# A change to a kernel

A Trainium2 kernel in raw Bass. Each change is traced through the code before it is run; then its result is given, and at the end why.

## The inputs

From the reference program:

~~~python
D_MODEL = 1024
BATCH = 1
SEQ = 256
DEPTH = 2
CHUNK = 64
D_MIX = D_MODEL
D_SSM = D_MIX // 2
SSM_GROUP_DIM = 16
SSM_GROUPS = D_SSM // SSM_GROUP_DIM
SSM_STATE = 64
D_ATTN = D_MIX - D_SSM
HEAD_DIM = 64
N_HEADS = D_ATTN // HEAD_DIM
N_KV_HEADS = 2
GQA_GROUP = N_HEADS // N_KV_HEADS
WINDOW = 128
WINDOW_CHUNKS = WINDOW // CHUNK
D_IN = D_SSM + D_ATTN + 2 * N_KV_HEADS * HEAD_DIM
D_FF = 2816
N_EXPERTS = 8
TOP_K = 2
D_FF_EXPERT = 3584
MOE_BLOCK = 128
N_DENSE = (DEPTH + 1) // 2
N_MOE = DEPTH // 2
RMS_EPS = 1e-6
NEG_INF = -1e30
kernel_name = "hybrid_s5_swa_sink_moe_adaln_trunk"
~~~

The reference program's inputs, by name, type and shape:

~~~text
x: float32 [1, 256, 1024]
c: float32 [1, 1024]
norm_mix_g: float32 [2, 1024]
norm_ffn_g: float32 [2, 1024]
w_ada: float32 [2, 1024, 6144]
b_ada: float32 [2, 6144]
w_in: float32 [2, 1024, 1280]
ssm_lam_re: float32 [2, 32, 64]
ssm_lam_im: float32 [2, 32, 64]
ssm_b_re: float32 [2, 32, 64, 16]
ssm_b_im: float32 [2, 32, 64, 16]
ssm_c_re: float32 [2, 32, 16, 64]
ssm_c_im: float32 [2, 32, 16, 64]
ssm_d: float32 [2, 512]
ssm_log_step: float32 [2, 32]
ssm_w_glu: float32 [2, 512, 512]
attn_sinks: float32 [2, 8]
out_norm_ssm_g: float32 [2, 512]
out_norm_attn_g: float32 [2, 512]
w_out: float32 [2, 1024, 1024]
ffn_w_gate: float32 [1, 1024, 2816]
ffn_w_up: float32 [1, 1024, 2816]
ffn_w_down: float32 [1, 2816, 1024]
moe_w_router: float32 [1, 1024, 8]
moe_w_gate: float32 [1, 8, 1024, 3584]
moe_w_up: float32 [1, 8, 1024, 3584]
moe_w_down: float32 [1, 8, 3584, 1024]
final_norm_g: float32 [1024]
~~~

## The kernel

This version passes the check below. Parts that the changes do not touch are left out, as marked.

~~~python
import math
from contextlib import ExitStack
import concourse.bass as bass
from concourse import mybir
F32 = mybir.dt.float32
F32R = mybir.dt.float32r
I32 = mybir.dt.int32
ALU = mybir.AluOpType
ACT = mybir.ActivationFunctionType
AX = mybir.AxisListType.X
P = 128
D = 1024
KC = D // P
T = 256
TT = T // P
DEPTH = 2
D_SSM, GROUP, STATE = 512, 16, 64
UT = D_SSM // P
PAIRS = (D_SSM // GROUP) * STATE // P
GT = P // GROUP
HD, HEADS, KVH = 64, 8, 2
HPK = HEADS // KVH
CH = 64
NCH = T // CH
D_FF = 2816
FT = D_FF // P
E, F_E = 8, 3584
FE_T = F_E // P
FG = F_E // 512
# ... lines 30 to 34 left out
TWO_PI_MID = math.floor((2 * math.pi - TWO_PI_HI) * 2 ** 21) / 2 ** 21
# ... lines 36 to 43 stand in the diff
                  ("log_step", PAIRS), ("d_skip", UT), ("g_ssm", UT), ("g_attn", UT), ("sinks", HEADS)):
# ... lines 45 to 53 left out
SH_M, SC_M, G_M, SH_F, SC_F, G_F = range(6)
def build(nc, x, small, prm, bc, cst, w_ada, b_ada, w_in, w_glu, w_out, w_gate, w_up, w_down,
          moe_gate, moe_up, moe_down, final_g, out):
    with ExitStack() as ctx:
        sem = lambda name: ctx.enter_context(nc.semaphore(name))
        at = [(nc.sbuf_base + 63) // 64 * 64]
        def place(name, shape, dt=F32, offset=None):
            size = 4
            for n in shape[1:]:
                size *= n
            if offset is None:
                offset = at[0]
                at[0] += (size + 63) // 64 * 64
            return nc.alloc_sbuf_tensor_at(name, shape, dt, offset=offset)
        def region(nbytes):
            start = at[0]
            at[0] += nbytes
            return start
        ring = place("ring", [P, SLOTS, 2048])
        r_split = region(4 * 8192)
        r_tab = region(32768)
        r_blk = region(32768)
        xs = place("xs", [P, TT, D])
        xn = place("xn", [P, TT, D])
        r_hT = region(8192)
        hT = place("hT", [P, KC, T], offset=r_hT)
        gate_m = place("gate_m", [P, D])
        gate_f = place("gate_f", [P, D])
        k_st = place("k_st", [P, N_CST])
# ... lines 83 to 89 stand in the diff
        rstd = place("rstd", [P, TT])
# ... lines 91 to 103 left out
        kz = place("kz", [P, KVH, T], offset=r_split + 16384)
# ... lines 105 to 107 left out
        st_re = place("st_re", [P, 2, T], offset=r_split + 24576)
        st_im = place("st_im", [P, 2, T], offset=r_split + 26624)
# ... lines 110 to 116 stand in the diff
        b_im = place("b_im", [P, PAIRS, P], offset=r_blk + 8192)
        c_re = place("c_re", [P, PAIRS, P], offset=r_blk + 16384)
# ... lines 119 to 121 left out
        z_im = [z[:, 2 * b + 1, :].rearrange("p (q n) -> p q n", q=2) for b in range(2)]
# ... lines 123 to 131 stand in the diff
        hg = place("hg", [P, KC, P], offset=r_tab + 43008)
        hg_hi = place("hg_hi", [P, KC, P], F32R, offset=r_tab + 47104)
        hg_lo = place("hg_lo", [P, KC, P], F32R, offset=r_tab + 51200)
        y_sb = place("y_sb", [P, D], offset=r_tab + 55296)
# ... lines 136 to 142 stand in the diff
        idx_f = place("idx_f", [P, TT, 8])
# ... lines 144 to 150 left out
        over_f = place("over_f", [P, 1])
# ... lines 152 to 157 stand in the diff
        def par(l, name):
            a, b = PRM[name]
            return prms[:, l, a:b]
        ident, ones = const("ident"), const("ones")
# ... lines 162 to 164 left out
        w_router = smalls[:, KC:KC + KC * E].rearrange("p (k e) -> p k e", e=E)
        loaded = [sem(f"slot{i}_loaded") for i in range(SLOTS)]
# ... lines 167 to 173 stand in the diff
        projected, proj_out = sem("projected"), sem("proj_out")
        sv_step, sv_angle, sv_trig, sv_ready = (sem(n) for n in ("sv_step", "sv_angle", "sv_trig", "sv_ready"))
        table0, table1 = sem("table0"), sem("table1")
        matrices, bu_psum, bu_used, scanned, rotated = (
            sem(n) for n in ("matrices", "bu_psum", "bu_used", "scanned", "rotated"))
        y_psum, y_skip, y_gelu = sem("y_psum"), sem("y_skip"), sem("y_gelu")
        glu_psum, glu_sig, ssm_sq, attn_sq, ss_psum = (
            sem(n) for n in ("glu_psum", "glu_sig", "ssm_sq", "attn_sq", "ss_psum"))
        kz_zero = sem("kz_zero")
# ... lines 183 to 190 stand in the diff
        e_silu, e_prod, e_turned, eT_high, eT_ready = (
            sem(n) for n in ("e_silu", "e_prod", "e_turned", "eT_high", "eT_ready"))
        sel_made, sel_turned, selT_ready, gathered, hg_mod, hg_high, hg_ready = (
            sem(n) for n in ("sel_made", "sel_turned", "selT_ready", "gathered", "hg_mod", "hg_high", "hg_ready"))
        y_out, scattered, added = sem("y_out"), sem("scattered"), sem("added")
# ... lines 196 to 199 left out
            def link(ins):
                done[0] += 1
                ins.then_inc(s, 1)
                eng.wait_ge(s, done[0])
            return link
# ... lines 205 to 221 stand in the diff
            for j in range(8):
                if j in (0, 2, 4):
# ... lines 224 to 252 stand in the diff
        block = ctx.enter_context(nc.Block())
        @block.sync
        def _(sp):
            sp.dma_start(smalls[:], small).then_inc(small_in, 16)
            sp.dma_start(prms[:], prm).then_inc(small_in, 16)
            sp.dma_start(k_st[:], cst).then_inc(small_in, 16)
            sp.dma_start(xs[:], x[0].rearrange("(t p) d -> p t d", p=P)).then_inc(x_in, 16)
            def load(n):
                src, shape, _ = stream[n]
# ... lines 262 to 267 left out
            def load_job(job, expert, first=False):
                def expert_cols(w, k0, kn, c0, cn):
                    return w[bass.ds(expert, 1)].rearrange("a (k p) n -> p (a k) n", p=P)[:, k0:k0 + kn, c0:c0 + cn]
                for k in range(PER_JOB):
                    if k < 4 * FG:
                        w = (moe_gate, moe_up)[k // 2 % 2][0]
                        src, shape = expert_cols(w, 4 * (k % 2), 4, 512 * (k // 4), 512), (4, 512)
                    else:
                        src, shape = expert_cols(moe_down[0], 2 * (k - 4 * FG), 2, 0, D), (2, D)
# ... lines 277 to 283 stand in the diff
                load_job(job, job)
            sp.wait_ge(routed, 1)
# ... lines 286 to 294 left out
        def make_table(eng, ops, l, link, ready):
            ops.memset(cos_t[:, :, 0:1], 1.0)
            link(ops.memset(sin_t[:, :, 0:1], 0.0))
            for m in range(8):
                n = 1 << m
                wide = lambda v: v[:, m, l, :].unsqueeze(2).to_broadcast([P, PAIRS, n])
# ... lines 301 to 307 stand in the diff
                ops.tensor_tensor(s1, s0, cl, ALU.mult)
                link(ops.tensor_tensor(tt, c0, sl, ALU.mult))
# ... lines 310 to 315 left out
        def _(pool):
# ... lines 317 to 323 stand in the diff
            def make_matrices(l):
# ... lines 325 to 327 left out
                if l:
                    pool.wait_ge(down_psum, FT // 2)
# ... lines 330 to 352 left out
            def turn_back(l, j):
# ... lines 354 to 366 left out
                nc.gpsimd.tensor_tensor(st_im[:], st_im[:], st_t[:], ALU.add).then_inc(rotated, 1)
            load_params(0)
            load_gate(gate_m, b_ada[0, G_M * D:(G_M + 1) * D], gbias_in)
            load_gate(gate_f, b_ada[0, G_F * D:(G_F + 1) * D], gbias_in)
            nc.gpsimd.memset(kz[:], 0.0).then_inc(kz_zero, 1)
# ... lines 372 to 387 stand in the diff
            pool.wait_ge(x_updated, 3)
            load_gate(gate_m, final_g, fg_in)
        @block.scalar
        def _(act):
            link = chain(act, act_step)
# ... lines 393 to 398 stand in the diff
                A(rstd[:], rstd[:], ACT.Sqrt).then_inc(deviation, 1)
            def modulate(n):
                which = n % 2
                act.wait_ge((mod_mix, mod_ffn)[which], n // 2 + 1)
                act.wait_ge(turned, 4 * (n + 1))
# ... lines 404 to 415 left out
            for l in range(DEPTH):
# ... lines 417 to 422 left out
                def gelu(u):
                    act.wait_ge(y_skip, 4 * l + u + 1)
                    A(yT[:, u, :], yT[:, u, :], ACT.Gelu_apprx_tanh).then_inc(y_gelu, 1)
                for j in range(8):
                    act.wait_ge(projected, 12 * l + 5 + j)
                    bank = ps[:, 7, 0:T]
                    if j < 4:
                        nc.scalar.mul(qT[:, j, :], bank, HD ** -0.5).then_inc(proj_out, 1)
                    elif j == 4:
                        act.wait_ge(kz_zero, 1)
                        link(nc.scalar.copy(kz[0:HD, 0, :], ps[0:HD, 7, 0:T]))
                        nc.scalar.copy(kz[HD:P, 1, :], ps[HD:P, 7, 0:T]).then_inc(proj_out, 1)
                    else:
                        nc.scalar.copy(vt[:, j - 5, :], ps[:, 7, 0:P]).then_inc(proj_out, 1)
# ... lines 437 to 453 left out
                A(head_rs[:], head_ss[:], ACT.Sqrt).then_inc(head_dev, 1)
# ... lines 455 to 465 stand in the diff
            more = act.value_load(over[0:1, 0:1], min_val=0, max_val=1)
            def gathered_high(job):
# ... lines 468 to 474 stand in the diff
            gathered_high(0)
            def act_job(job):
# ... lines 477 to 484 stand in the diff
                        act.wait_ge(sel_turned, job + 1)
# ... lines 486 to 492 stand in the diff
                    if (k - 10) % 4 == 0 and 0 <= g < FG:
# ... lines 494 to 508 left out
        def _(dve):
            link = chain(dve, dve_step)
            V = nc.vector
            TTo, TS, STT = V.tensor_tensor, V.tensor_scalar, V.scalar_tensor_tensor
            def norm(n):
# ... lines 514 to 517 left out
                if n < 4:
                    link(TS(xn[:, 0, :], xs[:, 0, :], rstd[:, 0:1], None, ALU.mult))
                    TS(xn[:, 1, :], xs[:, 1, :], rstd[:, 1:2], None, ALU.mult).then_inc(normed, 1)
                else:
# ... lines 522 to 534 stand in the diff
            def modulate(n):
                which = n % 2
                dve.wait_ge(turned, 4 * n + 2)
                for kc in range(4):
                    TS(hT[:, kc, :], ps[:, 2 + kc // 2, 256 * (kc % 2):256 * (kc % 2) + 256],
                       mod_a[:, which, kc:kc + 1], mod_s[:, which, kc:kc + 1], ALU.mult, ALU.add).then_inc(hT_dve, 1)
# ... lines 541 to 580 left out
            V.tensor_copy(c_wide[:], c_act[:].unsqueeze(2).to_broadcast([P, KC, P])).then_inc(c_spread, 1)
            norm(0)
            state_scalars()
            make_table(dve, V, 0, link, table0)
            for l in range(DEPTH):
# ... lines 586 to 592 stand in the diff
                def skip(u):
                    dve.wait_ge(y_psum, 8 * l + 2 * u + 2)
# ... lines 595 to 605 stand in the diff
                    cs, sn = cos_t[:, 2 * j:2 * j + 2, :], sin_t[:, 2 * j:2 * j + 2, :]
# ... lines 607 to 617 left out
                    for q in range(2):
                        decay = sv["dec"][:, l, 2 * j + q:2 * j + q + 1].to_broadcast([P, T])
# ... lines 620 to 634 stand in the diff
                V.tensor_copy(sc[HD:P, 0], banks(HD, P, 2))
                V.tensor_copy(sc[0:HD, 0, :, 0:CH], banks(0, HD, 2)[:, :, 0:CH])
# ... lines 637 to 678 left out
                for n in range(2):
                    dve.wait_ge(out_psum, 4 * l + 2 * n + 2)
                    for t in range(TT):
                        s_bank, a_bank = (2 + t, 4 + t) if n == 0 else (6 + t, t)
                        part = slice(512 * n, 512 * n + 512)
# ... lines 684 to 690 left out
                ins.then_inc(x_updated, 1)
# ... lines 692 to 703 stand in the diff
                            part = slice(512 * n, 512 * n + 512)
                            link(TTo(resid[:, n, :], ps[:, bank, :], gate_f[:, part], ALU.mult))
# ... lines 706 to 757 left out
            def add_products(job):
                dve.wait_ge(scattered, job + 1)
                dve.wait_ge(added, 4 * job)
                for t in range(TT):
                    for h in range(2):
                        part = slice(512 * h, 512 * h + 512)
                        STT(acc[:, t, part], ps[:, (4, 5, 1, 3)[2 * t + h], :], gate_of[:, t, bass.ds(job, 1)],
                            acc[:, t, part], ALU.mult, ALU.add).then_inc(added, 1)
            choose(0)
            gathered_mod(0)
            gathered_low(0)
# ... lines 769 to 777 stand in the diff
                    if (k - 5) % 4 == 0 and 0 <= g < FG:
# ... lines 779 to 781 left out
                    if (k - 10) % 4 == 0 and 0 <= g < FG:
                        dve.wait_ge(eT_high, FG * job + g + 1)
                        hi = eT_hi[:, 4 * g:4 * g + 4, :].rearrange("p f n -> p (f n)").bitcast(F32)
# ... lines 785 to 800 left out
            with dve.Else():
# ... lines 802 to 808 stand in the diff
            ins.then_inc(x_updated, 1)
            norm(4)
# ... lines 811 to 836 stand in the diff
                    for t in range(TT):
                        c0 = 256 * (kc % 2) + P * t
                        ins = nc.tensor.transpose(ps[:, 2 + kc // 2, c0:c0 + P], xn[:, t, P * kc:P * kc + P], ident)
# ... lines 840 to 849 stand in the diff
                turn(2 * l)
                pe.wait_ge(hT_dve, 8 * l + 4)
                pe.wait_ge(hT_act, 8 * l + 4)
# ... lines 853 to 868 left out
                def read_out(j):
# ... lines 870 to 872 left out
                    for q in range(2):
                        for mat, st in ((c_re, st_re), (c_im, st_im)):
                            first = j % 2 == 0 and q == 0 and mat is c_re
# ... lines 876 to 880 left out
                for j in range(8):
# ... lines 882 to 885 left out
                    else:
                        w = chunk(pe, at_in[l, 4])
                        for kc in range(KC):
# ... lines 889 to 900 stand in the diff
                pe.wait_ge(proj_out, 12 * (l + 1))
# ... lines 902 to 944 left out
# ... lines 945 to 951 stand in the diff
                    for t in range(TT):
                        bank = ((2, 4), (6, 0))[n // 2][n % 2] + t
# ... lines 954 to 956 left out
                    ins.then_inc(out_psum, 1)
                turn(2 * l + 1)
# ... lines 959 to 977 stand in the diff
                            for h in range(2):
                                for k in range(2):
                                    f = 2 * n + k
# ... lines 981 to 986 stand in the diff
                            start=(kc == 0), stop=(kc == KC - 1))
# ... lines 988 to 992 left out
            M(ps[:, 7, 2 * E:3 * E], ones, chosen[:, 0, 0:E], start=True, stop=False)
# ... lines 994 to 1000 stand in the diff
# ... lines 1001 to 1012 left out
# ... lines 1013 to 1020 stand in the diff
                        if half == 0 and which == 0 and g == 1:
# ... lines 1022 to 1045 stand in the diff
                        pe.wait_ge(sel_made, TT * (job + 1))
# ... lines 1047 to 1072 left out
def kernel(x, c, norm_mix_g, norm_ffn_g, w_ada, b_ada, w_in, ssm_lam_re, ssm_lam_im,
# ... lines 1074 to 1080 left out
    cols = lambda v: np.asarray(v).reshape(-1, P).T
# ... lines 1082 to 1109 left out
    for name, a in (("x", x), ("small", small), ("prm", prm), ("bc", bc), ("cst", cst), ("w_ada", w_ada),
# ... lines 1111 to 1114 left out
        args.append(nc.dram_tensor(name + "_dram", arrays[name + "_dram"].shape, F32, kind="ExternalInput").ap())
    args.append(nc.dram_tensor("out_dram", (1, T, D), F32, kind="ExternalOutput").ap())
# ... lines 1117 to 1119 left out
~~~

## The check

Each version is built for the chip and then run in the instruction-level simulator with its race detector on. The run must end, and the outputs must be finite and agree with the reference within bounds. A version can fail by a data race, a semaphore race, a deadlock, NaN or inf, wrong values, a read of memory that it has not written, or a refusal by the build. The simulator fills memory that was never written with NaN and refuses most reads of bytes that still belong to an earlier tile.

## Change 1, to the kernel above

~~~diff
--- before.py
+++ after.py
@@ -36,8 +36,10 @@
 TWO_PI_LO = 2 * math.pi - TWO_PI_HI - TWO_PI_MID
 ROUND = 1.5 * 2.0 ** 23
 SLOTS = 7
-SPLITS = 2
+UNIT = 1024
+SPLITS = 4
 PER_JOB = 4 * FG + FE_T // 2
+UPJ = 2 * PER_JOB
 PRM = {}
 _at = 0
 for _name, _n in (("b_ada", 48), ("g_mix", 8), ("g_ffn", 8), ("lam_re", PAIRS), ("lam_im", PAIRS),
@@ -83,7 +85,10 @@
         prms = place("prms", [P, DEPTH, N_PRM])
         smalls = place("smalls", [P, KC + KC * E])
         c_act = place("c_act", [P, KC])
-        c_wide = place("c_wide", [P, KC, P])
+        r_wide = region(4096)
+        c_wide = place("c_wide", [P, KC, P], offset=r_wide)
+        gate_f1 = place("gate_f1", [P, D], offset=r_wide)
+        mod_raw = place("mod_raw", [P, 6 * KC])
         mod_a = place("mod_a", [P, 2, KC])
         mod_s = place("mod_s", [P, 2, KC])
         sq_sum = place("sq_sum", [P, TT])
@@ -110,7 +115,7 @@
         st_t = place("st_t", [P, 2, T], offset=r_split + 28672)
         bcs = place("bcs", [P, 4, 256], offset=r_split + 24576)
         resid = place("resid", [P, 2, 512], offset=r_split + 20480)
-        tab_t = place("tab_t", [P, PAIRS, P], offset=r_split)
+        tab_t = [place("tab_t0", [P, PAIRS, P], offset=r_split), xn[:].rearrange("p t (q n) -> p (t q) n", n=P)]
         cos_t = place("cos_t", [P, PAIRS, T], offset=r_tab)
         sin_t = place("sin_t", [P, PAIRS, T], offset=r_tab + 16384)
         b_re = place("b_re", [P, PAIRS, P], offset=r_blk)
@@ -123,9 +128,11 @@
         sc = xn[:, :, :].rearrange("p t (h n) -> p t h n", h=HEADS)
         pT = place("pT", [P, TT, HEADS, P], offset=r_hT)
         a_T = place("a_T", [P, FT, T], offset=r_blk)
-        sil = place("sil", [P, 2, T], offset=r_blk + FT * T * 4)
-        w_hi = [place(f"w_hi{i}", [P, 2048], F32R, offset=r_split + 16384 * i) for i in range(SPLITS)]
-        w_lo = [place(f"w_lo{i}", [P, 2048], F32R, offset=r_split + 16384 * i + 8192) for i in range(SPLITS)]
+        hT_hi = place("hT_hi", [P, KC, T], F32R, offset=r_blk + FT * T * 4)
+        hT_lo = place("hT_lo", [P, KC, T], F32R, offset=r_hT)
+        sil = place("sil", [P, 2 * T], offset=r_blk + FT * T * 4 + 8192)
+        w_hi = [place(f"w_hi{i}", [P, UNIT], F32R, offset=r_split + 8192 * i) for i in range(SPLITS)]
+        w_lo = [place(f"w_lo{i}", [P, UNIT], F32R, offset=r_split + 8192 * i + 4096) for i in range(SPLITS)]
         e_act = place("e_act", [P, F_E], offset=r_tab)
         eT_hi = place("eT_hi", [P, FE_T, P], F32R, offset=r_tab + 14336)
         eT_lo = place("eT_lo", [P, FE_T, P], F32R, offset=r_tab + 28672)
@@ -136,7 +143,10 @@
         e_sil = place("e_sil", [P, 512], offset=r_tab + 59392)
         sel = place("sel", [P, TT, CAP], offset=r_tab + 61440)
         selT = place("selT", [P, TT, P], offset=r_tab + 62464)
-        acc = place("acc", [P, TT, D])
+        r_acc = region(8192)
+        acc = place("acc", [P, TT, D], offset=r_acc)
+        mod_acc = place("mod_acc", [P, 2, 512], offset=r_acc)
+        mod_diag = place("mod_diag", [P, 4, P], offset=r_acc + 4096)
         lg = place("lg", [P, TT, E])
         top = place("top", [P, TT, 8])
         idx = place("idx", [P, TT, 8], mybir.dt.uint32)
@@ -152,6 +162,8 @@
         over = place("over", [P, 1], I32)
         assert at[0] <= nc.sbuf_usable_end, at[0]
         ps = ctx.enter_context(nc.psum_tensor("ps", [P, 8, 512], F32))
+        def mod_bank(m):
+            return m % 2 if m < 10 + GG - 1 else 2 + m % 2
         def const(name):
             a, b = CST[name]
             return k_st[:, a:b]
@@ -167,7 +179,8 @@
         small_in, x_in, bc_in, gbias_in, fg_in, stored = (
             sem(n) for n in ("small_in", "x_in", "bc_in", "gbias_in", "fg_in", "stored"))
         c_silu, c_spread = sem("c_silu"), sem("c_spread")
-        mod_psum, mod_mix, mod_ffn, gates = sem("mod_psum"), sem("mod_mix"), sem("mod_ffn"), sem("gates")
+        mod_psum, mod_taken, mod_summed, mod_mix, mod_ffn = (
+            sem(n) for n in ("mod_psum", "mod_taken", "mod_summed", "mod_mix", "mod_ffn"))
         x_updated, squares, variance, deviation, normed = (
             sem(n) for n in ("x_updated", "squares", "variance", "deviation", "normed"))
         turned, hT_dve, hT_act = sem("turned"), sem("hT_dve"), sem("hT_act")
@@ -183,8 +196,8 @@
         scores, shifted, exps, probs, probs_T, pT_act, pT_dve, pv_psum = (
             sem(n) for n in ("scores", "shifted", "exps", "probs", "probs_T", "pT_act", "pT_dve", "pv_psum"))
         head_var, head_dev, head_ready = sem("head_var"), sem("head_dev"), sem("head_ready")
-        out_psum, gu_psum, gu_silu, gu_out, down_psum = (
-            sem(n) for n in ("out_psum", "gu_psum", "gu_silu", "gu_out", "down_psum"))
+        out_psum, hT_high, hT_split, gu_silu, gu_out, down_psum = (
+            sem(n) for n in ("out_psum", "hT_high", "hT_split", "gu_silu", "gu_out", "down_psum"))
         logits, diff, diff_e, picked, rank_psum, routed = (
             sem(n) for n in ("logits", "diff", "diff_e", "picked", "rank_psum", "routed"))
         e_high, e_low, e_free = sem("e_high"), sem("e_low"), sem("e_free")
@@ -205,17 +218,23 @@
         stream = []
         def cols(w, k0, kn, c0, cn):
             return w.rearrange("(k p) n -> p k n", p=P)[:, k0:k0 + kn, c0:c0 + cn]
-        mods = [0]
+        ON_DVE = [(0, 5), (0, 7), (0, 9), (0, 10), (0, 11)] + [(1, cg) for cg in range(12)]
+        MODS = [(0, cg) for cg in range(12)] + [(1, cg) for cg in range(12)]
         def stream_mod(l, cg):
-            mods[0] += 1
+            if (l, cg) in ON_DVE:
+                used = (mod_summed, ON_DVE.index((l, cg)) + 1)
+            else:
+                used = (mod_psum, MODS.index((l, cg)) + 1)
             for half in range(2):
-                stream.append((cols(w_ada[l], 4 * half, 4, 512 * cg, 512), (4, 512), (mod_psum, mods[0])))
-            return len(stream) - 2
+                stream.append((cols(w_ada[l], 4 * half, 4, 512 * cg, 512), (4, 512), used))
+            at_mod[l, cg] = len(stream) - 2
+        FFN_MODS = MODS[10:]
+        GG = FT // 2
         at_mod, at_in, at_glu, at_out, at_gu, at_down = {}, {}, {}, {}, {}, {}
         for l in range(DEPTH):
             if l == 0:
                 for cg in range(4):
-                    at_mod[l, cg] = stream_mod(l, cg)
+                    stream_mod(0, cg)
             for u in range(2):
                 at_in[l, u] = len(stream)
                 stream.append((cols(w_in[l], 0, KC, 256 * u, 256), (KC, 256), (projected, 12 * l + 2 * u + 2)))
@@ -224,29 +243,32 @@
                     at_in[l, 2 + j // 2] = len(stream)
                     stream.append((cols(w_in[l], 0, KC, 512 + 128 * j, 256), (KC, 256),
                                    (projected, 12 * l + (6, 0, 8, 0, 12)[j])))
-                at_mod[l, 4 + j] = stream_mod(l, 4 + j)
+                if l == 0 and j < 6:
+                    stream_mod(0, 4 + j)
             at_glu[l] = len(stream)
             stream.append((cols(w_glu[l], 0, UT, 0, D_SSM), (UT, D_SSM), (glu_psum, 4 * l + 4)))
             for n in range(4):
                 at_out[l, n] = len(stream)
                 stream.append((cols(w_out[l], 4 * (n % 2), 4, 512 * (n // 2), 512), (4, 512), (out_psum, 4 * l + n + 1)))
             if l == 0:
-                for g in range(FT // 2):
+                for g in range(GG):
                     at_gu[g] = len(stream)
-                    for w in (w_gate, w_up):
-                        stream.append((cols(w[0], 0, KC, 256 * g, 256), (KC, 256), (gu_psum, 2 * g + 2)))
-                    if g in (1, 3, 5, 7):
-                        at_mod[1, g // 2] = stream_mod(1, g // 2)
-                for n in range(FT // 2):
+                    for i, w in enumerate((w_gate, w_up)):
+                        stream.append((cols(w[0], 0, KC, 256 * g, 256), (KC, 256), (e_low, 4 * g + 2 * i + 2)))
+                    stream_mod(*FFN_MODS[g])
+                for n in range(GG):
                     at_down[n] = len(stream)
                     stream.append((cols(w_down[0], 2 * n, 2, 0, D), (2, D), (down_psum, n + 1)))
+                    if n in (1, 4, 7):
+                        stream_mod(*FFN_MODS[GG + n // 3])
+        U0 = 4 * GG
         base = len(stream)
         def slot(n, shape):
             return ring[:, n % SLOTS, :].rearrange("p (a b) -> p a b", a=shape[0])
         def chunk(eng, n):
             eng.wait_ge(loaded[n % SLOTS], 16 * (n // SLOTS + 1))
             return slot(n, stream[n][1])
-        assert PER_JOB % SLOTS == 0 and PER_JOB % SPLITS == 0
+        assert PER_JOB % SLOTS == 0 and UPJ % SPLITS == 0 and U0 % SPLITS == 0 and len(FFN_MODS) == GG + 3
         turns = PER_JOB // SLOTS
         def loaded_by(job, k):
             return 16 * ((base + k) // SLOTS + 1) + 16 * turns * job
@@ -277,7 +299,7 @@
                     if first and k < SLOTS:
                         sp.wait_ge(*stream[base + k - SLOTS][2])
                     else:
-                        sp.wait_ge(e_low, PER_JOB * job + k - SLOTS + 1)
+                        sp.wait_ge(e_low, U0 + UPJ * job + 2 * (k - SLOTS + 1))
                     sp.dma_start(slot(base + k, shape), src).then_inc(loaded[(base + k) % SLOTS], 16)
             load_job(0, 0, first=True)
             with sp.Fori(1, E) as job:
@@ -301,7 +323,7 @@
                 cl, sl = wide(pw_c), wide(pw_s)
                 c0, s0 = cos_t[:, :, 0:n], sin_t[:, :, 0:n]
                 c1, s1 = cos_t[:, :, n:2 * n], sin_t[:, :, n:2 * n]
-                tt = tab_t[:, :, 0:n]
+                tt = tab_t[l][:, :, 0:n]
                 ops.tensor_tensor(c1, c0, cl, ALU.mult)
                 link(ops.tensor_tensor(tt, s0, sl, ALU.mult))
                 link(ops.tensor_tensor(c1, c1, tt, ALU.subtract))
@@ -317,7 +339,7 @@
             link = chain(pool, pool_step)
             def load_params(l):
                 if l:
-                    pool.wait_ge(y_psum, 8 * l)
+                    pool.wait_ge(gu_out, GG)
                 pool.dma_start(bcs[:], bc[l]).then_inc(bc_in, 16)
             def load_gate(dst, src, s):
                 pool.dma_start(dst[:], src.partition_broadcast(P)).then_inc(s, 16)
@@ -372,16 +394,17 @@
             make_matrices(0)
             for j in range(8):
                 turn_back(0, j)
-            load_params(1)
             pool.wait_ge(x_updated, 1)
             pool.wait_ge(gbias_in, 32)
             load_gate(gate_m, b_ada[1, G_M * D:(G_M + 1) * D], gbias_in)
             pool.wait_ge(bu_used, 8)
             pool.wait_ge(out_psum, 4)
+            pool.wait_ge(mod_psum, 9)
+            pool.wait_ge(gbias_in, 48)
+            load_gate(gate_f1, b_ada[1, G_F * D:(G_F + 1) * D], gbias_in)
+            pool.wait_ge(turned, 8)
             make_table(pool, nc.gpsimd, 1, link, table1)
-            pool.wait_ge(x_updated, 2)
-            pool.wait_ge(gbias_in, 48)
-            load_gate(gate_f, b_ada[1, G_F * D:(G_F + 1) * D], gbias_in)
+            load_params(1)
             make_matrices(1)
             for j in range(8):
                 turn_back(1, j)
@@ -393,6 +416,8 @@
             A = nc.scalar.activation
             def norm(n):
                 act.wait_ge(x_updated, n) if n else act.wait_ge(x_in, 16)
+                if n == 2:
+                    act.wait_ge(table1, 1)
                 for t in range(TT):
                     A(xn[:, t, :], xs[:, t, :], ACT.Square, accum_out=sq_sum[:, t:t + 1]).then_inc(squares, 1)
                 act.wait_ge(variance, n + 1)
@@ -455,11 +480,26 @@
                 norm(2 * l + 1)
                 modulate(2 * l + 1)
                 if l == 0:
-                    for f in range(FT):
-                        act.wait_ge(gu_psum, f + 1)
-                        if f >= 2:
-                            act.wait_ge(gu_out, f - 1)
-                        A(sil[:, f % 2, :], ps[:, 2 + 2 * (f % 2), 0:T], ACT.Silu).then_inc(gu_silu, 1)
+                    act.wait_ge(hT_dve, 8)
+                    act.wait_ge(hT_act, 8)
+                    link(nc.scalar.copy(hT_hi[:, 4:, :], hT[:, 4:, :]))
+                    nc.scalar.copy(hT_hi[:, 0:4, :], hT[:, 0:4, :]).then_inc(hT_high, 1)
+                    def silu(g):
+                        act.wait_ge(e_free, SPLITS + 4 * (g + 1))
+                        if g:
+                            act.wait_ge(gu_out, g)
+                        A(sil[:], ps[:, 2 + 2 * (g % 2), :], ACT.Silu).then_inc(gu_silu, 1)
+                    act.wait_ge(e_free, SPLITS)
+                    for g in range(GG):
+                        for i in range(4):
+                            u = 4 * g + i
+                            src = chunk(act, at_gu[g] + i // 2)
+                            if u >= SPLITS:
+                                act.wait_ge(e_free, u + 1)
+                            nc.scalar.copy(w_hi[i][:], src[:, 4 * (i % 2):4 * (i % 2) + 4, :]).then_inc(e_high, 1)
+                        if g:
+                            silu(g - 1)
+                    silu(GG - 1)
             act.wait_ge(diff, 1)
             A(g2[:], g2[:], ACT.Exp).then_inc(diff_e, 1)
             act.wait_ge(routed, 1)
@@ -468,7 +508,7 @@
                 act.wait_ge(hg_mod, job + 1)
                 nc.scalar.copy(hg_hi[:], hg[:]).then_inc(hg_high, 1)
             def products_out(job):
-                act.wait_ge(e_free, PER_JOB * job + SPLITS)
+                act.wait_ge(e_free, U0 + UPJ * job + SPLITS)
                 act.wait_ge(scattered, job)
                 for h in range(2):
                     nc.scalar.copy(y_sb[:, 512 * h:512 * h + 512], ps[:, 6 + h, :]).then_inc(y_out, 1)
@@ -477,8 +517,10 @@
                 for k in range(PER_JOB):
                     n = base + k
                     act.wait_ge(loaded[n % SLOTS], loaded_by(job, k))
-                    act.wait_ge(e_free, PER_JOB * job + k + 1)
-                    nc.scalar.copy(w_hi[k % SPLITS][:], ring[:, n % SLOTS, :]).then_inc(e_high, 1)
+                    for u in (2 * k, 2 * k + 1):
+                        act.wait_ge(e_free, U0 + UPJ * job + u + 1)
+                        nc.scalar.copy(w_hi[u % SPLITS][:],
+                                       ring[:, n % SLOTS, UNIT * (u % 2):UNIT * (u % 2) + UNIT]).then_inc(e_high, 1)
                     if k == 1:
                         products_out(job)
                     if k == 6:
@@ -486,7 +528,7 @@
                         nc.scalar.copy(selT[:].rearrange("p t n -> p (t n)"), ps[:, 4, 0:T]).then_inc(selT_ready, 1)
                     g = (k - 5) // 4
                     if (k - 5) % 4 == 0 and 0 <= g < FG:
-                        act.wait_ge(e_free, PER_JOB * job + SPLITS + 4 * g + 4)
+                        act.wait_ge(e_free, U0 + UPJ * job + SPLITS + 2 * (4 * g + 4))
                         act.wait_ge(e_prod, FG * job + g)
                         A(e_sil[:], ps[:, g % 2, :], ACT.Silu).then_inc(e_silu, 1)
                     g = (k - 10) // 4
@@ -522,13 +564,41 @@
                     dve.wait_ge(fg_in, 16)
                     link(STT(xn[:, 0, :], xs[:, 0, :], rstd[:, 0:1], gate_m[:], ALU.mult, ALU.mult))
                     STT(xn[:, 1, :], xs[:, 1, :], rstd[:, 1:2], gate_m[:], ALU.mult, ALU.mult).then_inc(normed, 1)
-            def finish_mod(l, which, count):
-                dve.wait_ge(mod_psum, count)
-                bank = which if which == 0 or l == 0 else 1
+            def take(l, cg):
+                m = MODS.index((l, cg))
+                dve.wait_ge(mod_psum, m + 1)
+                bank = ps[:, mod_bank(m), :]
+                if cg // 2 in (G_M, G_F):
+                    dve.wait_ge(gbias_in, 32 if l == 0 else 64)
+                    dst = (gate_m if cg // 2 == G_M else (gate_f, gate_f1)[l])[:, 512 * (cg % 2):512 * (cg % 2) + 512]
+                    ins = TTo(dst, dst, bank, ALU.add)
+                else:
+                    if m:
+                        dve.wait_ge(mod_taken, m)
+                    for i in range(4):
+                        ins = V.tensor_tensor_reduce(mod_diag[:, i, :], bank[:, P * i:P * i + P], ident, 1.0, 0.0,
+                                                     ALU.mult, ALU.add, mod_raw[:, 4 * cg + i:4 * cg + i + 1])
+                ins.then_inc(mod_taken, 1)
+            def sum_mod(l, cg, ks):
+                d = ON_DVE.index((l, cg))
+                part = mod_acc[:, d % 2, :]
+                for k in ks:
+                    w = chunk(dve, at_mod[l, cg] + k // 4)[:, k % 4, :]
+                    if k == 0:
+                        if d >= 2:
+                            dve.wait_ge(mod_psum, MODS.index(ON_DVE[d - 2]) + 1)
+                        link(TS(part, w, c_act[:, 0:1], None, ALU.mult))
+                    elif k < KC - 1:
+                        link(STT(part, w, c_act[:, k:k + 1], part, ALU.mult, ALU.add))
+                    else:
+                        STT(part, w, c_act[:, k:k + 1], part, ALU.mult, ALU.add).then_inc(mod_summed, 1)
+            def finish_mod(l, which):
+                dve.wait_ge(mod_taken, 12 * l + (4 if which == 0 else 10))
                 b = par(l, "b_ada").rearrange("p (m k) -> p m k", k=KC)
+                raw = mod_raw[:].rearrange("p (m k) -> p m k", k=KC)
                 shift, scale = (SH_M, SC_M) if which == 0 else (SH_F, SC_F)
-                link(TTo(mod_s[:, which, :], ps[:, bank, 0:KC], b[:, shift, :], ALU.add))
-                link(STT(mod_a[:, which, :], ps[:, bank, KC:2 * KC], 1.0, b[:, scale, :], ALU.add, ALU.add))
+                link(TTo(mod_s[:, which, :], raw[:, shift, :], b[:, shift, :], ALU.add))
+                link(STT(mod_a[:, which, :], raw[:, scale, :], 1.0, b[:, scale, :], ALU.add, ALU.add))
                 TTo(mod_a[:, which, :], mod_a[:, which, :], par(l, ("g_mix", "g_ffn")[which]),
                     ALU.mult).then_inc((mod_mix, mod_ffn)[which], 1)
                 dve.wait_ge((mod_mix, mod_ffn)[which], l + 1)
@@ -586,7 +656,9 @@
                 if l:
                     norm(2)
                 else:
-                    finish_mod(0, 0, 4)
+                    for cg in range(4):
+                        take(0, cg)
+                    finish_mod(0, 0)
                 modulate(2 * l)
                 if l:
                     dve.wait_ge(table1, 1)
@@ -595,11 +667,6 @@
                     d0 = PRM["d_skip"][0] + u
                     STT(yT[:, u, :], uT[:, u, :], prms[:, l, d0:d0 + 1], ps[:, 6, 0:T],
                         ALU.mult, ALU.add).then_inc(y_skip, 1)
-                def gate_sum(j):
-                    dve.wait_ge(mod_psum, 12 * l + 5 + j)
-                    dve.wait_ge(gbias_in, 32 if l == 0 else 64)
-                    dst = (gate_m if j < 2 else gate_f)[:, 512 * (j % 2):512 * (j % 2) + 512]
-                    TTo(dst, dst, ps[:, 0, :], ALU.add).then_inc(gates, 1)
                 for j in range(8):
                     b = 2 + 2 * (j % 2)
                     re, im = (ps[:, b + m, :].rearrange("p (q n) -> p q n", q=2) for m in (0, 1))
@@ -620,15 +687,16 @@
                         for v in (zr, zi):
                             ins = V.tensor_tensor_scan(v[:, q, :], decay, v[:, q, :], 0.0, ALU.mult, ALU.add)
                     ins.then_inc(scanned, 1)
-                    if j in (1, 2):
-                        gate_sum(j - 1)
+                    if l == 0 and j in (1, 3, 5):
+                        sum_mod(0, 4 + j, range(KC))
+                    if l == 0:
+                        for cg in {1: (4,), 3: (5, 6), 5: (7, 8), 7: (9,)}.get(j, ()):
+                            take(0, cg)
                     if j in (3, 5, 7):
                         skip((j - 3) // 2)
-                    if j == 7:
-                        finish_mod(l, 1, 12 * l + 10)
-                        gate_sum(6)
                 skip(3)
-                gate_sum(7)
+                if l == 0:
+                    finish_mod(0, 1)
                 dve.wait_ge(scores, 2 * (l + 1))
                 dve.wait_ge(rotated, 8 * (l + 1))
                 banks = lambda p0, p1, b: ps[p0:p1, b:b + 2, :].rearrange("p b (h n) -> p (b h) n", n=P)
@@ -692,12 +760,33 @@
                 norm(2 * l + 1)
                 modulate(2 * l + 1)
                 if l == 0:
-                    for f in range(FT):
-                        dve.wait_ge(gu_silu, f + 1)
-                        TTo(a_T[:, f, :], sil[:, f % 2, :], ps[:, 3 + 2 * (f % 2), 0:T], ALU.mult).then_inc(gu_out, 1)
-                        if f == 17:
-                            finish_mod(1, 0, 16)
-                    dve.wait_ge(down_psum, FT // 2)
+                    dve.wait_ge(hT_high, 1)
+                    TTo(hT_lo[:], hT[:], hT_hi[:].bitcast(F32), ALU.subtract).then_inc(hT_split, 1)
+                    def product(g):
+                        dve.wait_ge(gu_silu, g + 1)
+                        TTo(a_T[:, 2 * g:2 * g + 2, :].rearrange("p f n -> p (f n)"), sil[:],
+                            ps[:, 3 + 2 * (g % 2), :], ALU.mult).then_inc(gu_out, 1)
+                    for g in range(GG):
+                        for i in range(4):
+                            dve.wait_ge(e_high, 4 * g + i + 1)
+                            part = ring[:, (at_gu[g] + i // 2) % SLOTS, UNIT * (i % 2):UNIT * (i % 2) + UNIT]
+                            TTo(w_lo[i][:], part, w_hi[i][:].bitcast(F32), ALU.subtract).then_inc(e_low, 1)
+                            if g:
+                                sum_mod(*FFN_MODS[g - 1], (2 * i, 2 * i + 1))
+                            if i == 2 and g >= 2:
+                                take(*FFN_MODS[g - 2])
+                        if g:
+                            product(g - 1)
+                    sum_mod(*FFN_MODS[GG - 1], range(KC))
+                    product(GG - 1)
+                    take(*FFN_MODS[GG - 2])
+                    for i in range(3):
+                        sum_mod(*FFN_MODS[GG + i], range(KC))
+                        take(*FFN_MODS[GG + i - 1])
+                    take(*FFN_MODS[GG + 2])
+                    finish_mod(1, 0)
+                    finish_mod(1, 1)
+                    dve.wait_ge(down_psum, GG)
                     for t in range(TT):
                         for n in range(2):
                             bank = (6, 7, 0, 1)[2 * t + n]
@@ -769,9 +858,10 @@
             def dve_one(job):
                 for k in range(PER_JOB):
                     n = base + k
-                    dve.wait_ge(e_high, PER_JOB * job + k + 1)
-                    TTo(w_lo[k % SPLITS][:], ring[:, n % SLOTS, :], w_hi[k % SPLITS][:].bitcast(F32),
-                        ALU.subtract).then_inc(e_low, 1)
+                    for u in (2 * k, 2 * k + 1):
+                        dve.wait_ge(e_high, U0 + UPJ * job + u + 1)
+                        TTo(w_lo[u % SPLITS][:], ring[:, n % SLOTS, UNIT * (u % 2):UNIT * (u % 2) + UNIT],
+                            w_hi[u % SPLITS][:].bitcast(F32), ALU.subtract).then_inc(e_low, 1)
                     if k == 3:
                         add_products(job)
                     g = (k - 5) // 4
@@ -802,7 +892,7 @@
                 add_products(E)
                 dve.wait_ge(added, 4 * (E + 1))
             for t in range(TT):
-                link(TTo(acc[:, t, :], acc[:, t, :], gate_f[:], ALU.mult))
+                link(TTo(acc[:, t, :], acc[:, t, :], gate_f1[:], ALU.mult))
                 ins = TTo(xs[:, t, :], xs[:, t, :], acc[:, t, :], ALU.add)
                 if t == 0:
                     link(ins)
@@ -811,26 +901,21 @@
         @block.tensor
         def _(pe):
             M = nc.tensor.matmul
-            def mod_cols(l, cg, bank, col):
-                n = at_mod[l, cg]
-                first = col == 0
+            def mod_wide(l, cg):
+                m = MODS.index((l, cg))
+                if m >= 2:
+                    pe.wait_ge(mod_taken, m - 1)
                 for half in range(2):
-                    w = chunk(pe, n + half)
-                    for m in range(4):
-                        for k in range(4):
-                            ins = M(ps[:, bank, col + m:col + m + 1], w[:, k, P * m:P * m + P],
-                                    c_act[:, 4 * half + k:4 * half + k + 1],
-                                    start=(first and half == 0 and m == 0 and k == 0),
-                                    stop=(half == 1 and k == 3), skip_group_check=True)
-                ins.then_inc(mod_psum, 1)
-            def mod_wide(l, cg):
-                n = at_mod[l, cg]
-                for half in range(2):
-                    w = chunk(pe, n + half)
+                    w = chunk(pe, at_mod[l, cg] + half)
                     for k in range(4):
-                        ins = M(ps[:, 0, :], c_wide[:, 4 * half + k, :], w[:, k, :],
+                        ins = M(ps[:, mod_bank(m), :], c_wide[:, 4 * half + k, :], w[:, k, :],
                                 start=(half == 0 and k == 0), stop=(half == 1 and k == 3))
                 ins.then_inc(mod_psum, 1)
+            def mod_ones(l, cg):
+                m, d = MODS.index((l, cg)), ON_DVE.index((l, cg))
+                pe.wait_ge(mod_taken, m - 1)
+                pe.wait_ge(mod_summed, d + 1)
+                M(ps[:, mod_bank(m), :], ones, mod_acc[:, d % 2, :], start=True, stop=True).then_inc(mod_psum, 1)
             def turn(n):
                 pe.wait_ge(normed, n + 1)
                 for kc in range(KC):
@@ -840,10 +925,9 @@
                     if kc % 2:
                         ins.then_inc(turned, 1)
             pe.wait_ge(small_in, 48)
-            pe.wait_ge(c_silu, 1)
+            pe.wait_ge(c_spread, 1)
             for cg in range(4):
-                mod_cols(0, cg, 0, 4 * cg)
-            pe.wait_ge(c_spread, 1)
+                mod_wide(0, cg)
             for l in range(DEPTH):
                 if l:
                     pe.wait_ge(x_updated, 2)
@@ -889,12 +973,10 @@
                             ins = M(ps[:, 7, 0:P], hT[:, kc, CH * (j - 5):CH * (j - 5) + P], w[:, kc, P:2 * P],
                                     start=(kc == 0), stop=(kc == KC - 1))
                         ins.then_inc(projected, 1)
-                    if j in (0, 1, 6, 7):
-                        if j:
-                            pe.wait_ge(gates, 4 * l + (0, 1, 0, 0, 0, 0, 2, 3)[j])
-                        mod_wide(l, 4 + j)
-                    else:
-                        mod_cols(l, 4 + j, 1, 4 * (j - 2))
+                    if l == 0 and j in (2, 4, 6):
+                        mod_ones(0, 3 + j)
+                    if l == 0 and j in (0, 2, 4):
+                        mod_wide(0, 4 + j)
                     read_out(j)
                     if j + 2 < 8:
                         drive(j + 2)
@@ -945,7 +1027,6 @@
                 pe.wait_ge(head_ready, l + 1)
                 pe.wait_ge(ssm_sq, 2 * (l + 1))
                 pe.wait_ge(attn_sq, 2 * (l + 1))
-                pe.wait_ge(gates, 4 * (l + 1))
                 pe.wait_ge(mod_ffn, l + 1)
                 for n in range(4):
                     w = chunk(pe, at_out[l, n])
@@ -959,19 +1040,30 @@
                 pe.wait_ge(hT_dve, 8 * l + 8)
                 pe.wait_ge(hT_act, 8 * l + 8)
                 if l == 0:
-                    for f in range(FT):
-                        if f >= 2:
-                            pe.wait_ge(gu_out, f - 1)
-                        for which in range(2):
-                            w = chunk(pe, at_gu[f // 2] + which)
-                            for kc in range(KC):
-                                ins = M(ps[:, 2 + 2 * (f % 2) + which, 0:T], w[:, kc, P * (f % 2):P * (f % 2) + P],
-                                        hT[:, kc, :], start=(kc == 0), stop=(kc == KC - 1))
-                        ins.then_inc(gu_psum, 1)
-                        if f in (3, 7, 11, 15):
-                            mod_cols(1, f // 4, 0, 4 * (f // 4))
-                    pe.wait_ge(mod_mix, 2)
-                    pe.wait_ge(gu_out, FT)
+                    pe.wait_ge(hT_split, 1)
+                    pe.sem_inc(e_free, SPLITS)
+                    for g in range(GG):
+                        if g >= 2:
+                            pe.wait_ge(gu_out, g - 1)
+                        for i in range(4):
+                            pe.wait_ge(e_low, 4 * g + i + 1)
+                            hi, lo = (v[i][:].rearrange("p (k n) -> p k n", k=4) for v in (w_hi, w_lo))
+                            for kk in range(4):
+                                kc = 4 * (i % 2) + kk
+                                for f in range(2):
+                                    o = ps[:, 2 + 2 * (g % 2) + i // 2, T * f:T * f + T]
+                                    part = slice(P * f, P * f + P)
+                                    M(o, hi[:, kk, part], hT_hi[:, kc, :], start=(kc == 0 and f == 0), stop=False,
+                                      skip_group_check=True)
+                                    M(o, hi[:, kk, part], hT_lo[:, kc, :], start=False, stop=False,
+                                      skip_group_check=True)
+                                    ins = M(o, lo[:, kk, part], hT_hi[:, kc, :], start=False, stop=(kc == KC - 1),
+                                            skip_group_check=True)
+                            ins.then_inc(e_free, 1)
+                        if g:
+                            mod_ones(*FFN_MODS[g - 1])
+                    pe.wait_ge(gu_out, GG)
+                    pe.wait_ge(mod_taken, 10 + GG - 1)
                     for n in range(FT // 2):
                         w = chunk(pe, at_down[n])
                         for t in range(TT):
@@ -981,6 +1073,8 @@
                                     ins = M(ps[:, (6, 7, 0, 1)[2 * t + h], :], a_T[:, f, P * t:P * t + P],
                                             w[:, k, 512 * h:512 * h + 512], start=(f == 0), stop=(f == FT - 1))
                         ins.then_inc(down_psum, 1)
+                        if n in (1, 4, 7, 10):
+                            mod_ones(*FFN_MODS[GG - 1 + n // 3])
             for t in range(TT):
                 for kc in range(KC):
                     ins = M(ps[:, 6, E * t:E * t + E], hT[:, kc, P * t:P * t + P], w_router[:, kc, :],
@@ -994,7 +1088,6 @@
             M(ps[:, 7, 2 * E:3 * E], ones, chosen[:, 1, 0:E], start=False, stop=True).then_inc(rank_psum, 1)
             pe.wait_ge(routed, 1)
             more = pe.value_load(over[0:1, 0:1], min_val=0, max_val=1)
-            pe.sem_inc(e_free, SPLITS)
             def gather(job):
                 pe.wait_ge(sel_made, TT * (job + 1))
                 for kc in range(KC):
@@ -1013,8 +1106,6 @@
             def pe_one(job):
                 pe.wait_ge(hg_ready, job + 1)
                 for k in range(PER_JOB):
-                    hi, lo = w_hi[k % SPLITS], w_lo[k % SPLITS]
-                    pe.wait_ge(e_low, PER_JOB * job + k + 1)
                     if k < 4 * FG:
                         g, which, half = k // 4, k // 2 % 2, k % 2
                         bank = ps[:, 2 * which + g % 2, :]
@@ -1022,24 +1113,32 @@
                             pe.wait_ge(added, 4 * (job + 1))
                         if half == 0 and which == 0 and g >= 2:
                             pe.wait_ge(e_prod, FG * job + g - 1)
-                        for kc in range(4):
-                            kk = 4 * half + kc
-                            part = slice(512 * kc, 512 * kc + 512)
-                            M(bank, hg_hi[:, kk, :], hi[:, part], start=(kk == 0), stop=False)
-                            M(bank, hg_lo[:, kk, :], hi[:, part], start=False, stop=False)
-                            ins = M(bank, hg_hi[:, kk, :], lo[:, part], start=False, stop=(kk == KC - 1))
+                        for i in range(2):
+                            u = 2 * k + i
+                            hi, lo = w_hi[u % SPLITS], w_lo[u % SPLITS]
+                            pe.wait_ge(e_low, U0 + UPJ * job + u + 1)
+                            for kc in range(2):
+                                kk = 4 * half + 2 * i + kc
+                                part = slice(512 * kc, 512 * kc + 512)
+                                M(bank, hg_hi[:, kk, :], hi[:, part], start=(kk == 0), stop=False)
+                                M(bank, hg_lo[:, kk, :], hi[:, part], start=False, stop=False)
+                                ins = M(bank, hg_hi[:, kk, :], lo[:, part], start=False, stop=(kk == KC - 1))
+                            ins.then_inc(e_free, 1)
                     else:
                         for i in range(2):
+                            u = 2 * k + i
+                            hi, lo = w_hi[u % SPLITS], w_lo[u % SPLITS]
+                            pe.wait_ge(e_low, U0 + UPJ * job + u + 1)
                             f = 2 * (k - 4 * FG) + i
                             if f % 4 == 0:
                                 pe.wait_ge(eT_ready, FG * job + f // 4 + 1)
                             for h in range(2):
-                                part = slice(D * i + 512 * h, D * i + 512 * h + 512)
+                                part = slice(512 * h, 512 * h + 512)
                                 bank = ps[:, 6 + h, :]
                                 M(bank, eT_hi[:, f, :], hi[:, part], start=(f == 0), stop=False)
                                 M(bank, eT_lo[:, f, :], hi[:, part], start=False, stop=False)
                                 ins = M(bank, eT_hi[:, f, :], lo[:, part], start=False, stop=(f == FE_T - 1))
-                    ins.then_inc(e_free, 1)
+                            ins.then_inc(e_free, 1)
                     if k == 1:
                         scatter(job)
                     if k == 3:
~~~

### Trace

1. Hunks in order.
- Constants: UNIT=1024, SPLITS 2→4, PER_JOB=42, UPJ=84.
- Placement: `gate_f1` shares `r_wide` with `c_wide`; new `mod_raw`; layer 1's `tab_t` becomes `xn`; `hT_hi` and `sil` go in `r_blk`; `hT_lo` sits on `hT`; four `w_hi`/`w_lo` pairs fill `r_split`; `mod_acc` and `mod_diag` sit on `acc`.
- Semaphores: `mod_taken`, `mod_summed`, `hT_high` and `hT_split` come in; `gates` and `gu_psum` go.
- Stream: `ON_DVE`, `MODS`, `FFN_MODS`, layer 1 modulation chunks moved into layer 0's FFN; MoE thresholds become U0+UPJ*job.
- Pool: load and table order. ACT: FFN weight split. DVE: `take`, `sum_mod`, `product`. PE: `mod_wide`, `mod_ones`, split FFN, MoE in half chunks.

2. Byte ranges. `a_T` takes 22*256*4 = 22528 bytes, `hT_hi` ends at 30720 and `sil` at 32768, the exact size of `r_blk`. The four split pairs take 4*8192 = 32768, the exact size of `r_split`. The only new space is about 192 bytes for `mod_raw`, so no sum is needed.

3. Is `c_wide` dead before `gate_f1` lands? PE's `mod_psum` order is 1..4 for columns 0..3, 5 for (0,4), 6 ones (0,5), 7 wide (0,6), 8 ones (0,7), 9 wide (0,8), 10 ones (0,9). The last wide one is the ninth, and `pool.wait_ge(mod_psum, 9)` stands before the load. Gate bias counts are 32, 48, 64, with pool waits of 32 and 48 between issues, and layer 1's `take` waits for 64. That overlay is ordered.

4. Does `xn` as a table temporary clash? Pool waits `turned` 8, so both of layer 0's turns have read it. ACT's `norm(2)` waits `table1` before its squares write `xn`, and DVE comes after the squares. The view has 2*8 = 16 blocks of 128, equal to PAIRS. Closed.

5. Layer 0 mixer handshake. DVE takes column 4 at j=1, 5 and 6 at j=3, 7 and 8 at j=5, 9 at j=7. PE at j=2 needs `mod_taken` 4 then 5, at j=4 needs 6 then 7, at j=6 needs 8. Each is supplied by a DVE trip one j earlier. Banks 0 and 1 alternate, and a bank is rewritten only after its former occupant's take. `finish_mod(0, 1)` waits 10, and PE's wait on `mod_ffn` stands before the output projection writes banks 0 and 1, which replaces the removed `gates` wait.

6. FFN handshake. `e_free` starts at 4. Unit u=0 needs no wait beyond 4; u=4 needs 5, PE's unit 0. `silu(0)` needs 8, the end of group 0. PE at g=2 needs `gu_out` 1, given by DVE at the end of g=1. At g=5, `mod_ones(FFN_MODS[4])` has m=14 and needs `mod_taken` 13, that is `take(FFN_MODS[2])`, done by DVE in trip 4. Loads: each group has four chunks over seven slots, so the second chunk of g+1 waits on the modulation chunk of g−1, which DVE sums in trip g, earlier than it is needed. Last trip: m=19 uses bank 1, m=20 uses bank 2, after `gu_out` 11. PE waits `mod_taken` 20 before the down projection touches banks 0 and 1. No cycle appears.

7. PSUM flags. `start=(kc == 0 and f == 0)` clears the whole bank once; by the Trainium skill's PSUM page the f=1 columns then overwrite and later accumulate. Operand pairs are F32R on both sides. The gate `take` has one PSUM input; the reduce has one PSUM and one SBUF input. Legal.

8. `hT_lo` over `hT`: ACT's two copies of `hT` finish before `hT_high`, then DVE subtracts in place, element for element, and PE uses only `hT_hi` and `hT_lo` afterwards. Layer 1 rewrites `hT`. Closed.

9. What in `r_split` has to survive layer 0's FFN? Formerly the split buffers were used only in the MoE, after both mixers. Now ACT writes `w_hi[i]` in layer 0. Going through the aliases: `st_re`, `st_im`, `st_t`, `bcs` and `resid` are written before each use, with `load_params(1)` held by `pool.wait_ge(gu_out, GG)`. `tab_t0` serves layer 0 only. `kz` is different: `kz = place("kz", [P, KVH, T], offset=r_split + 16384)` covers 16384..18432.

10. Who writes `kz`? Pool does `nc.gpsimd.memset(kz[:], 0.0).then_inc(kz_zero, 1)` once, ahead of `make_matrices(0)`. ACT, per layer, writes only `kz[0:HD, 0, :]` and `kz[HD:P, 1, :]`, after `act.wait_ge(kz_zero, 1)`, the same value in both layers. The other two halves depend on the original zeros.

11. Does the new code write there? `w_hi[2]` has offset 16384*1 in the new spacing, 8192*2 = 16384, and length 4096, so it covers 16384..20480 on all 128 partitions. `nc.scalar.copy(w_hi[i][:], ...)` with i=2 runs in all eleven groups. The last leaves the first half of group 10's `w_up` chunk there. The first 2048 bytes of it lie exactly on `kz`.

12. Is it zeroed again? The pool sequence printed between the layers is gate loads, `make_table`, `load_params(1)`, `make_matrices(1)`. No memset of `kz` stands there. The body of `make_matrices` is partly left out, but it starts by waiting for nothing that orders a `kz` write against ACT, and the only visible increment of `kz_zero` is the single one. On the printed lines, layer 1 scores contract 128 partitions with 64 rows of up-projection weights where zeros belonged.

13. What form does it take? The bytes are written and finite, so no NaN. ACT's `w_hi` write is ordered before layer 1 through PE, DVE and the layer chain, so no race. Every score of layer 1 gains a sum of 64 foreign products of the other head's queries with weights, changing the softmax and then the router inputs.

14. The remaining MoE part: U0 = 44, so unit 0 of job 0 needs `e_free` 45 against 48 present; `products_out(0)` needs 48, fitting; UPJ and U0 are both divisible by 4. The zeroing of `acc` after `mod_acc` is in left-out lines and stays undecided.

15. Weighing: the handshakes and overlays check out, but the one-time zeros of `kz` are overwritten on every schedule before layer 1's attention. The forecast is finite wrong values; the remaining doubt is whether weights that small shift the output beyond the bound, or whether a left-out line zeroes `kz` again.

Verdict before the run: it gives wrong values (chance of passing: 14 in 100).

### Result

The version read memory that it had not written, or went out of bounds.

~~~text
RuntimeError: Attempt to read data for sbuf tensor kz_84 (id: 41) accessed memory that's potentially conflicting with
  - w_hi2_107 (line 69, 
~~~

## Trying a fix

Steps 9 to 12 found it. The message's `kz_84` is the tile `kz`, with id 41; `w_hi2_107` is `w_hi[2]`, whose bytes 16384..20480 cover it, and line 69 belongs to that entry. The message is cut there. Layer 1 needs fresh zeros.

~~~diff
--- before.py
+++ after.py
@@ -406,4 +406,5 @@
             make_table(pool, nc.gpsimd, 1, link, table1)
             load_params(1)
+            nc.gpsimd.memset(kz[:], 0.0).then_inc(kz_zero, 1)
             make_matrices(1)
             for j in range(8):
@@ -455,5 +456,5 @@
                         nc.scalar.mul(qT[:, j, :], bank, HD ** -0.5).then_inc(proj_out, 1)
                     elif j == 4:
-                        act.wait_ge(kz_zero, 1)
+                        act.wait_ge(kz_zero, l + 1)
                         link(nc.scalar.copy(kz[0:HD, 0, :], ps[0:HD, 7, 0:T]))
                         nc.scalar.copy(kz[HD:P, 1, :], ps[HD:P, 7, 0:T]).then_inc(proj_out, 1)
~~~

`load_params(1)` waits for `gu_out` at `GG`, which follows every `e_free` of the split, so the second memset comes after the last use of `w_hi[2]`. ACT then waits for `kz_zero` 2 before writing its halves, and `proj_out` carries that to PE. No space is added and the wait closes no cycle. `resid` lies above `kz`. The remaining risk is a later fault, such as left-out zeroing of `acc` before `mod_acc`. Chance of passing: 84 in 100.

The patched version passed the check.

The run confirms the patch, both hunks together; neither was tested alone, and the patched version was not run on a chip. It cures the fault: layer 1 gets real zeros, at the price of a second memset and a higher count in layer 1's wait. The forecast's "every `e_free` of the split" and "the last use of `w_hi[2]`" hold only for layer 0's FFN: the MoE raises `e_free` and writes `w_hi[u % SPLITS]` again, after layer 1's attention. Its `acc` remark rests on left-out lines.

## Why change 1 failed

The deciding rule stands under The check: the simulator refuses most reads of bytes that still belong to an earlier tile, here `w_hi[2]`, whose copies came before the read. Before the change the split buffers were used only in the MoE, after both mixers, so one memset of `kz` served both layers. A chip would be harmed too (not run): by the code, up-projection weights stand where `kz` needs zeros.

The trace in hindsight. Steps 9 to 12 reached the cause; step 13 went wrong in turning it into an outcome. "The bytes are written and finite, so no NaN" was taken to leave only wrong values. It was not asked under which name the bytes had been written. `nc.scalar.copy(w_hi[i][:], ...)` claims them for `w_hi[2]`, and layer 1's two copies write only half of `kz`, so a read of the other half stops the run before any output is compared. The read of `kz` itself stands in left-out lines; the message shows that there is one. Step 15 then weighed whether the numerical shift would exceed the bound, which the run never gets far enough to test.

Step 12 also says that `make_matrices` starts by waiting for nothing that orders a `kz` write against ACT. For layer 1 the code prints `pool.wait_ge(down_psum, FT // 2)`, which comes after ACT's last `w_hi` copy of layer 0's FFN through `gu_out`, though that wait writes no zeros. Step 5's "Each is supplied by a DVE trip one j earlier" fails for the count of 4, which the four `take(0, cg)` calls before the loop give; its order still holds. Step 14's open question about `acc` is not the reported fault, and the patched version passed without a change there.

To carry over. When a change starts using a buffer in another phase, list every tile that overlaps its bytes and look for one that is read later without being rewritten in full. If its bytes were last written under another name, expect this checker to refuse the read before any wrong value is compared.
